# A change to a kernel

A Trainium2 kernel in Tile for eight cores. Each change is traced through the code before it is run; then its result is given, and at the end why.

## The inputs

From the reference program:

~~~python
D_MODEL = 2048
BATCH = 1
SEQ = 256
DEPTH = 2
EPS = 1e-6
A_WIDTH = D_MODEL // 2
A_BLOCKS = 8
A_BLOCK = A_WIDTH // A_BLOCKS
A_CONV = 4
LRU_C = 8.0
B_WIDTH = D_MODEL // 2
B_HEAD = 64
B_HEADS = B_WIDTH // B_HEAD
B_DECAY_RANK = 64
B_AAA_RANK = 64
B_GATE_RANK = 160
B_PROJ = 3 * B_WIDTH + B_DECAY_RANK + B_AAA_RANK + B_GATE_RANK
B_SPLITS = (B_WIDTH, 2 * B_WIDTH, 3 * B_WIDTH, 3 * B_WIDTH + B_DECAY_RANK, 3 * B_WIDTH + B_DECAY_RANK + B_AAA_RANK)
B_LN_EPS = 64e-5
EVEN_IN = 2 * A_WIDTH + B_PROJ
C_WIDTH = 2 * D_MODEL
C_HEADS = 8
C_HEAD = C_WIDTH // C_HEADS
C_QKV_BLOCK = 4
C_CONV = 4
C_CHUNK = 64
D_FF = 5632
FFN_CONV = 3
N_EVEN = (DEPTH + 1) // 2
N_ODD = DEPTH // 2
kernel_name = 'hybrid_rglru_rwkv7_mlstm_convffn'
~~~

The reference program's inputs, by name, type and shape, before any split over the cores:

~~~text
x: bfloat16 [1, 256, 2048]
even_norm: bfloat16 [1, 2048]
even_w_in: bfloat16 [1, 2048, 5408]
a_conv_w: bfloat16 [1, 4, 1024]
a_conv_b: bfloat16 [1, 1024]
a_w_r: bfloat16 [1, 8, 128, 128]
a_b_r: bfloat16 [1, 1024]
a_w_i: bfloat16 [1, 8, 128, 128]
a_b_i: bfloat16 [1, 1024]
a_lambda: bfloat16 [1, 1024]
b_mu: bfloat16 [1, 3360]
b_w0: bfloat16 [1, 1024]
b_w_up: bfloat16 [1, 64, 1024]
b_a0: bfloat16 [1, 1024]
b_a_up: bfloat16 [1, 64, 1024]
b_g_up: bfloat16 [1, 160, 1024]
b_k_k: bfloat16 [1, 1024]
b_k_a: bfloat16 [1, 1024]
b_r_k: bfloat16 [1, 16, 64]
b_ln_w: bfloat16 [1, 1024]
b_ln_b: bfloat16 [1, 1024]
even_w_out: bfloat16 [1, 2048, 2048]
odd_norm: bfloat16 [1, 2048]
odd_w_in: bfloat16 [1, 2048, 8192]
c_conv_w: bfloat16 [1, 4, 4096]
c_conv_b: bfloat16 [1, 4096]
c_w_q: bfloat16 [1, 1024, 4, 4]
c_w_k: bfloat16 [1, 1024, 4, 4]
c_w_v: bfloat16 [1, 1024, 4, 4]
c_w_if: bfloat16 [1, 3, 4096, 16]
c_b_if: bfloat16 [1, 16]
c_ln_w: bfloat16 [1, 4096]
c_skip: bfloat16 [1, 4096]
odd_w_out: bfloat16 [1, 4096, 2048]
ffn_norm: bfloat16 [2, 2048]
ffn_w_gate: bfloat16 [2, 2048, 5632]
ffn_w_up: bfloat16 [2, 2048, 5632]
ffn_conv_w: bfloat16 [2, 3, 5632]
ffn_conv_b: bfloat16 [2, 5632]
ffn_w_down: bfloat16 [2, 5632, 2048]
final_norm: bfloat16 [2048]
~~~

## The kernel

This version passes the check below. Parts that the changes do not touch are left out, as marked.

~~~python
from contextlib import ExitStack
import concourse.bass as bass
from concourse import mybir
from concourse.masks import make_identity
BF = mybir.dt.bfloat16
F32 = mybir.dt.float32
A = mybir.AluOpType
AF = mybir.ActivationFunctionType
ALL = ("core_a", "core_b", "hbm")
G8 = [list(range(8))]
DECAY = 0.6065306597126334
def input_shard_spec():
# ... lines 13 to 26 left out
class K:
# ... lines 28 to 39 left out
    def constants(self, P):
# ... lines 41 to 43 left out
        nc.gpsimd.affine_select(out=self.sel4[:], in_=self.sel4[:], pattern=[[-4, 32]], compare_op=A.is_ge, fill=0.0,
                                base=0, channel_multiplier=1)
        nc.gpsimd.affine_select(out=self.sel4[:], in_=self.sel4[:], pattern=[[4, 32]], compare_op=A.is_ge, fill=0.0,
                                base=3, channel_multiplier=-1)
        self.rmseps = P.tile([128, 1], F32, name="rmseps")
        nc.vector.memset(self.rmseps[:], 1e-6)
        self.idf = P.tile([128, 128], F32, name="idf")
        make_identity(nc, self.idf[:])
        self.idb = P.tile([128, 128], BF, name="idb")
        nc.vector.tensor_copy(out=self.idb[:], in_=self.idf[:])
        self.onesb = P.tile([128, 128], BF, name="onesb")
        nc.vector.memset(self.onesb[:], 1.0)
        self.mhalf = P.tile([128, 2], F32, name="mhalf")
        nc.vector.memset(self.mhalf[:], -0.5)
        self.mhalf4 = P.tile([128, 2, 2], F32, name="mhalf4")
        nc.vector.memset(self.mhalf4[:], -0.5)
        self.lneps = P.tile([128, 1], F32, name="lneps")
        nc.vector.memset(self.lneps[:], 64e-5)
        self.onesf = P.tile([128, 128], F32, name="onesf")
        nc.vector.memset(self.onesf[:], 1.0)
        self.zerof = P.tile([128, 128], F32, name="zerof")
        nc.vector.memset(self.zerof[:], 0.0)
    def masks(self, P, behind):
        nc = self.nc
        self.tri = P.tile([128, 128], F32, name="tri")
        nc.vector.memset(self.tri[:], 1.0)
        i_ = nc.gpsimd.affine_select(out=self.tri[:], in_=self.tri[:], pattern=[[1, 128]],
                                compare_op=A.is_ge, fill=0.0, base=0, channel_multiplier=-1)
        self.after(i_, behind)
        self.cmask = P.tile([128, 128], F32, name="cmask")
        nc.vector.memset(self.cmask[:], 0.0)
        i_ = nc.gpsimd.affine_select(out=self.cmask[:], in_=self.cmask[:], pattern=[[1, 128]],
                                compare_op=A.is_ge, fill=-1e30, base=0, channel_multiplier=-1)
        self.after(i_, behind)
    def e_masks(self, E, behind):
        nc = self.nc
        V, Q = nc.vector, nc.gpsimd
        self.blk = E.tile([128, 128], BF, name="blk")
        V.memset(self.blk[:], 0.0)
        V.memset(self.blk[0:64, 0:64], 1.0)
        V.memset(self.blk[64:128, 64:128], 1.0)
        self.m3 = E.tile([128, 3, 128], BF, name="m3")
        V.memset(self.m3[:], 1.0)
        for i in range(3):
            i_ = Q.affine_select(out=self.m3[:, i, :], in_=self.m3[:, i, :], pattern=[[1, 128]],
# ... lines 89 to 92 left out
        i_ = Q.affine_select(out=low[:], in_=low[:], pattern=[[-1, 128]], compare_op=A.is_gt, fill=0.0, base=0,
                             channel_multiplier=1)
# ... lines 95 to 107 left out
        V.tensor_mul(out=self.mT[:, 0, :], in0=dg[:, 0, :], in1=self.m3[:, 1, :])
        V.tensor_copy(out=self.mL[:, 0, :], in_=dg[:, 0, :])
# ... lines 110 to 113 left out
    def rows_to_cols(self, P, rows, n, name):
        nc = self.nc
        ps = self.sm.tile([128, n], BF, name="pcol", tag="sm")
        nc.tensor.transpose(ps[:], rows[0:n, :], self.idb[0:n, 0:n])
# ... lines 118 to 120 left out
    def load_params(self, P):
# ... lines 122 to 157 left out
        def rest(behind):
# ... lines 159 to 161 left out
            put("aconv", ins["a_conv_w"][0], 4)
# ... lines 163 to 170 left out
    def load_params2(self, P, E):
# ... lines 172 to 182 left out
        sq = lambda ap: ap.rearrange("(k p) -> k p", p=128)
# ... lines 184 to 202 left out
        put("c_skip", sq(ins["c_skip"][0, :]), 4)
        self.lwrow = P.tile([128, 512], BF, name="lwrow")
        dma(self.lwrow[:], ins["c_ln_w"][0:1, :].to_broadcast([128, 512]))
        put("odd_norm", sq(ins["odd_norm"][0, :]), 2)
        put("ffn_norm1", sq(ins["ffn_norm"][1, :]), 2)
        cb = P.tile([4, 128], BF, name="cbrow")
        dma(cb[:], sq(ins["c_conv_b"][0, :]))
        bif = P.tile([128, 16], BF, name="bif")
        dma(bif[:], ins["c_b_if"][0:1, :].to_broadcast([128, 16]))
        self.fing = P.tile([128, 256], BF, name="fing")
        dma(self.fing[:], ins["final_norm"][:].unsqueeze(0).to_broadcast([128, 256]))
# ... lines 214 to 229 left out
    def even(self, P, E):
        nc, ins, tc = self.nc, self.ins, self.tc
        pid = self.pids
        mm, sm = self.mm, self.sm
        V, S, T, Q = nc.vector, nc.scalar, nc.tensor, nc.gpsimd
        def f32(name, shape=(128, 256), tag=None):
            return E.tile(list(shape), F32, name=name, tag=tag or name)
# ... lines 237 to 255 left out
        pw = sm.tile([128, 4, 128], F32, name="pw", tag="sm")
        self.warm(pw, 8)
# ... lines 258 to 260 left out
        D = lambda i: dv[:, i:i + 1]
# ... lines 262 to 265 left out
        S.activation(out=junk[:], in_=xw[:], func=AF.Square, accum_out=ss[:])
        pt = sm.tile([128, 4, 128], BF, name="pt", tag="sm")
        for j in range(4):
            T.transpose(pt[:, j, :], xw[:, j * 128:(j + 1) * 128], self.idb[:])
        pss = sm.tile([128, 32], F32, name="pss", tag="sm")
        T.matmul(pss[:], ss[:].to_broadcast([128, 128]), self.sel4[:], start=True, stop=True)
        pw = sm.tile([128, 4, 128], F32, name="pw2", tag="sm")
        self.warm(pw, 4)
        rbo = E.tile([128, 32], F32, name="rbo")
        S.activation(out=rbo[:], in_=pss[:], func=AF.Ln, scale=1.0 / 2048, bias=self.rmseps[:, 0:1])
        rbi = S.activation(out=rbo[:], in_=rbo[:], func=AF.Exp, scale=-0.5)
        hg = E.tile([128, 16, 32], F32, name="hg")
        V.tensor_mul(out=hg[:].rearrange("p (s j) t -> p j s t", s=4),
                     in0=pt[:].rearrange("p j (t s) -> p j s t", s=4),
                     in1=p0[:, 0:16].rearrange("p (s j) -> p j s", s=4).unsqueeze(3).to_broadcast([128, 4, 4, 32]))
        hTo = bf("hTo", (128, 512))
        hTi = V.tensor_mul(out=hTo[:].rearrange("p (k t) -> p k t", k=16), in0=hg[:],
                     in1=rbo[:].unsqueeze(1).to_broadcast([128, 16, 32]))
# ... lines 284 to 290 left out
        V.tensor_copy(out=lr0[:], in_=pl0[:])
# ... lines 292 to 299 left out
        V.tensor_copy(out=lrp[:, 0:32], in_=plr[:, 0, :])
# ... lines 301 to 306 left out
        V.tensor_scalar(out=dv[:, 0:6], in0=pc[:, m0:m0 + 6], scalar1=-1.0, scalar2=1.0, op0=A.mult, op1=A.add)
        c1 = lambda k: pc[:, col[k]:col[k] + 1]
        for i, k in ((8, "b_w0"), (9, "b_a0"), (10, "b_k_a")):
            V.tensor_scalar_mul(D(i), c1(k), 0.5)
        V.tensor_scalar(out=D(11), in0=D(10), scalar1=-1.0, scalar2=1.0, op0=A.mult, op1=A.add)
        pw = sm.tile([128, 4, 128], F32, name="pw3", tag="sm")
        self.warm(pw, 4)
        lam = p0[:, 16:17]
        self.after(S.activation(out=D(12), in_=lam, func=AF.Abs), rbi)
        S.activation(out=D(13), in_=D(12), func=AF.Exp, scale=-1.0)
        S.activation(out=D(14), in_=D(13), func=AF.Ln, bias=1.0)
        S.activation(out=D(19), in_=D(14), func=AF.Tanh)
        V.tensor_scalar(out=D(15), in0=lam, scalar1=-1.0, scalar2=0.0, op0=A.mult, op1=A.max)
        V.tensor_add(out=D(16), in0=D(15), in1=D(14))
        V.tensor_scalar_mul(D(17), D(16), -4.0)
        V.tensor_scalar_mul(D(18), D(16), 4.0)
# ... lines 323 to 334 left out
        pK, pR, pV = [mm.tile([128, 256], F32, name=f"p{n_}", tag="mm") for n_ in "KRV"]
        prj = project(pK[:], 416)
        def mixl(name, b, mi, n=128, behind=None, behind2=None):
# ... lines 338 to 340 left out
            i_ = S.activation(out=dst, in_=src, func=AF.Copy, scale=dv[0:n, mi:mi + 1])
# ... lines 342 to 344 left out
            j_ = V.scalar_tensor_tensor(out=dst[:, :, 1:32], in0=src[:, :, 0:31], scalar=mu, in1=dst[:, :, 1:32],
                                        op0=A.mult, op1=A.add)
            if behind2 is not None:
                self.after(j_, behind2)
            j_ = V.scalar_tensor_tensor(out=dst[:, 1:8, 0], in0=src[:, 0:7, 31], scalar=mu, in1=dst[:, 1:8, 0],
                                        op0=A.mult, op1=A.add)
# ... lines 351 to 353 left out
        def mix(name, ps, mi, n=128, behind=None, behind2=None):
            t = f32("mx_" + name)
            i_ = S.activation(out=t[0:n], in_=ps, func=AF.Copy, scale=dv[0:n, mi:mi + 1])
            if behind is not None:
                self.after(i_, behind)
            j_ = V.scalar_tensor_tensor(out=t[0:n, 1:256], in0=ps[:, 0:255], scalar=pc[0:n, m0 + mi:m0 + mi + 1],
                                        in1=t[0:n, 1:256], op0=A.mult, op1=A.add)
# ... lines 361 to 366 left out
        S.activation(out=lo0[0:64], in_=l0[0:64], func=AF.Tanh)
        V.tensor_copy(out=lo0[64:128], in_=l0[64:128])
        zps = sm.tile([128, 256], F32, name="zps", tag="sm")
        i_ = T.matmul(zps[:], lora0[0:64, :], lo0[0:64, :], start=True, stop=True)
        self.after(i_, prj)
        aps = sm.tile([128, 256], F32, name="aps", tag="sm")
        i_ = T.matmul(aps[:], lora0[64:128, :], lo0[64:128, :], start=True, stop=True)
# ... lines 374 to 376 left out
        S.activation(out=kx2[:], in_=k[:], func=AF.Square, scale=c1("b_k_k"))
        thw = f32("thw")
        S.activation(out=thw[:], in_=zps[:], func=AF.Tanh, scale=0.5, bias=D(8))
        tha = f32("tha")
        thai = S.activation(out=tha[:], in_=aps[:], func=AF.Tanh, scale=0.5, bias=D(9))
        lw = f32("lw")
        V.tensor_scalar(out=lw[:], in0=thw[:], scalar1=-0.5 * DECAY, scalar2=-0.5 * DECAY, op0=A.mult, op1=A.add)
        L = f32("L", (128, 257))
        V.memset(L[:, 0:1], 0.0)
        scan = V.tensor_tensor_scan(out=L[:, 1:257], data0=self.onesf[:, 0:1].to_broadcast([128, 256]), data1=lw[:],
                             initial=0.0, op0=A.mult, op1=A.add)
# ... lines 388 to 390 left out
        for c in range(2):
            i_ = T.matmul(kps[:, c, :], kx2[:, c * 128:(c + 1) * 128], self.blk[:, 0:128:64], start=True, stop=True)
# ... lines 393 to 396 left out
        knp = Q.tensor_tensor(out=knt[:], in0=knt[:], in1=self.mhalf4[:], op=A.pow)
        kne = f32("kne", (128, 2, 128), "lw2t")
        i_ = V.tensor_copy(out=kne[:].rearrange("p c (h k) -> p (c h) k", h=2),
                           in_=knt[:].rearrange("p c h -> p (c h)").unsqueeze(2).to_broadcast([128, 4, 64]))
# ... lines 401 to 407 left out
        kf = f32("kf")
        i_ = Q.tensor_scalar(out=kf[:], in0=tha[:], scalar1=D(10), scalar2=D(11), op0=A.mult, op1=A.add)
        self.after(i_, knp)
        kfi = Q.tensor_mul(out=kf[:], in0=kf[:], in1=k[:])
# ... lines 412 to 414 left out
        gup0, gup1 = bf("gup0", (128, 128)), bf("gup1", (32, 128))
# ... lines 416 to 418 left out
        pdma(gup0[:], ins["b_g_up"][0, 0:128, :])
        pdma(gup1[:], ins["b_g_up"][0, 128:160, :])
# ... lines 421 to 425 left out
        for c in range(2):
            S.activation(out=Ep[:, c, :], in_=L[:, c * 128:c * 128 + 129], func=AF.Exp, bias=nlm[:, c:c + 1])
            S.activation(out=Em[:, c, :], in_=L[:, c * 128 + 1:c * 128 + 129], func=AF.Exp, scale=-1.0,
                         bias=L[:, c * 128 + 64:c * 128 + 65])
        gm = f32("gm", (128, 1))
        gmi = S.activation(out=gm[:], in_=L[:, 192:193], func=AF.Exp, bias=nlm[:, 0:1])
        kk = f32("kk")
        V.scalar_tensor_tensor(out=kk[:], in0=k[:], scalar=c1("b_k_k"), in1=kn[:].rearrange("p c t -> p (c t)"),
                               op0=A.mult, op1=A.mult)
# ... lines 435 to 439 left out
        V.scalar_tensor_tensor(out=tb[:], in0=tha[:], scalar=1.0, in1=kk[:], op0=A.add, op1=A.mult)
        bti = V.scalar_tensor_tensor(out=bt[:], in0=v2(tb), scalar=0.5, in1=Em[:], op0=A.mult, op1=A.mult)
        V.tensor_mul(out=AR[:, :, 1, :], in0=v2(r), in1=Ep[:, :, 1:129])
        kti = V.tensor_mul(out=kt_[:], in0=v2(kf), in1=Em[:])
        self.after(kti, bti)
        l1 = mixl("l1", 1, 4, behind=gmi, behind2=kti)
        hs = [slice(0, 64), slice(64, 128)]
        graw = bf("graw", (128, 2, 2, 4, 128))
        glt = bf("glt", (128, 2, 2, 128))
        pg = {}
        for h in range(2):
            ps = sm.tile([128, 2, 128], F32, name="gramt", tag="sm")
            for c in range(2):
                T.matmul(ps[:, c, :], AR[hs[h], c, 0, :], bt[hs[h], c, :], start=True, stop=True)
            (S.copy if h == 0 else V.tensor_copy)(out=glt[:, h], in_=ps[:])
        for c in range(2):
            for h in range(2):
                ps = sm.tile([128, 2, 128], F32, name="gram", tag="sm")
                i_ = T.matmul(ps[:], bt[hs[h], c, :], AR[hs[h], c, :, :], start=True, stop=True)
                if h == 0:
                    S.copy(out=graw[:, c, h, 0:2], in_=ps[:])
                elif c == 0:
                    V.tensor_copy(out=graw[:, c, h, 0:2], in_=ps[:])
                g11, gri = ps, i_
        for h in range(2):
            ps = mm.tile([128, 2, 2, 128], F32, name="gramk", tag="mm")
            for c in range(2):
                i_ = T.matmul(ps[:, c], kt_[hs[h], c, :], AR[hs[h], c, :, :], start=True, stop=True)
                self.after(i_, gri)
            S.copy(out=graw[:, :, h, 2:4, :], in_=ps[:])
        gri = i_
        adiag = bf("adiag", (128, 4, 128))
        XTs, Xs = [None, None], [None, None]
        idb2 = self.idb[:].unsqueeze(1).to_broadcast([128, 2, 128])
        loT = [bf(f"loT{c}", (128, 2, 3, 128)) for c in range(2)]
        lo = [bf(f"lo{c}", (128, 2, 3, 128)) for c in range(2)]
        def mbc(m, l):
            return m[:, l, :].unsqueeze(1).to_broadcast([128, 2, 128])
        for c in range(2):
            X = E.tile([128, 2, 128], BF, name=f"X{c}", bufs=2)
            XT = E.tile([128, 2, 128], BF, name=f"XT{c}", bufs=2)
            if c == 1:
                self.after(V.tensor_copy(out=graw[:, 1, 1, 0:2], in_=g11[:]), xti)
            V.tensor_mul(out=XT[:], in0=graw[:, c, :, 0, :], in1=mbc(self.mT, 0))
            xti = V.tensor_add(out=XT[:], in0=XT[:], in1=idb2)
            V.tensor_mul(out=lo[c][:, :, 0, :], in0=glt[:, :, c, :], in1=mbc(self.mL, 1))
            self.after(V.tensor_mul(out=X[:], in0=glt[:, :, c, :], in1=mbc(self.mL, 0)), xti)
            xi = V.tensor_add(out=X[:], in0=X[:], in1=idb2)
            Xs[c], XTs[c] = X, XT
        v = mix("v", pV[:], 2, behind=gmi, behind2=xi)
        vb = bf("vb")
        for l in (1, 2):
            for c in range(2):
                Q.tensor_mul(out=lo[c][:, :, l, :], in0=glt[:, :, c, :], in1=mbc(self.mL, l + 1))
        pA = mm.tile([128, 2, 256], F32, name="pA", tag="pa", bufs=1)
# ... lines 495 to 504 left out
        for l in range(3):
            pT, pTT, Ts, TTs, S2s, Zs = [], [], [], [], [], []
            for c in range(2):
                a = sm.tile([128, 2, 128], F32, name="slT", tag="sm")
                b = sm.tile([128, 2, 128], F32, name="slTT", tag="sm")
                for h in range(2):
                    T.matmul(a[:, h, :], XTs[c][:, h, :], lo[c][:, h, l, :], start=True, stop=True)
                for h in range(2):
                    pe = T.matmul(b[:, h, :], lo[c][:, h, l, :], XTs[c][:, h, :], start=True, stop=True)
                Tc, TT = bf(f"T{c}", (128, 2, 128)), bf(f"TT{c}", (128, 2, 128))
                V.tensor_copy(out=Tc[:], in_=a[:])
                S.copy(out=TT[:], in_=b[:])
                Ts.append(Tc)
                TTs.append(TT)
            if l < 2:
                fill(pe, 5)
            else:
                pri = mm.tile([128, 2, 256], F32, name="pri", tag="mm")
                T.matmul(pri[:, 0, :], wri[:, 0, :], xcb[:], start=True, stop=True)
                T.matmul(pri[:, 1, :], wri[:, 1, :], xcb[:], start=True, stop=True)
# ... lines 525 to 535 stand in the diff
                             skip_group_check=True)
                T.matmul(a[:], self.idb[:], idb2, start=True, stop=False, skip_group_check=True)
                for h in range(2):
                    pe = T.matmul(a[:, h, :], Ts[c][:, h, :], TTs[c][:, h, :], start=False, stop=True,
# ... lines 540 to 546 stand in the diff
                fill(pe, 5)
            else:
                tq = f32("tq", (128, 256), "tha")
                self.after(S.activation(out=tq[:], in_=thr[:], func=AF.Tanh, scale=D(18), bias=D(18)), zi)
                aa = f32("aa", (128, 256), "mx_l2")
                aai = S.activation(out=aa[:], in_=thr[:], func=AF.Exp, scale=D(17), bias=D(17))
                self.after(aai, zi)
# ... lines 554 to 567 stand in the diff
                for h in range(2):
                    T.matmul(b[:, h, :], Zs[c][:, h, :], S2s[c][:, h, :], start=True, stop=True)
                V.tensor_copy(out=XT[:], in_=b[:])
                if l < 2:
                    X = E.tile([128, 2, 128], BF, name=f"X{c}", bufs=2)
                    a = sm.tile([128, 2, 128], F32, name="slX", tag="sm")
                    for h in range(2):
                        pe = T.matmul(a[:, h, :], S2s[c][:, h, :], Zs[c][:, h, :], start=True, stop=True)
                    last = S.copy(out=X[:], in_=a[:])
                    Xs[c] = X
                XTs[c] = XT
            if l < 2:
                fill(pe, 2)
            if l == 0:
                pc3 = self.pc3 = self.rows_to_cols(P, self.pr3, self.pn3, "pc3")
# ... lines 583 to 609 stand in the diff
                ga = f32("ga")
                V.tensor_copy(out=ga[:], in_=pA[:, 1, :])
                pcv = mm.tile([128, 256], F32, name="pcv", tag="mm")
                for j in range(4):
                    T.matmul(pcv[:], adiag[:, j, :], xb[:, j:j + 256], start=(j == 0), stop=(j == 3))
                xcb, xc = bf("xcb"), f32("xc")
                S.activation(out=xcb[:], in_=pcv[:], func=AF.Identity, bias=C("a_conv_b"))
                S.activation(out=xc[:], in_=pcv[:], func=AF.Identity, bias=C("a_conv_b"))
                g1 = f32("g1", (128, 256), "lw")
                Q.tensor_mul(out=g1[:], in0=ga[:], in1=ga[:])
                Q.tensor_scalar(out=g1[:], in0=g1[:], scalar1=0.044715, scalar2=1.0, op0=A.mult, op1=A.add)
                Q.tensor_mul(out=g1[:], in0=g1[:], in1=ga[:])
                ps = sm.tile([128, 2, 128], BF, name="ptb", tag="sm")
                T.transpose(ps[:, 0, :], bt[:, 0, :], self.idb[:])
                T.transpose(ps[:, 1, :], kt_[:, 0, :], self.idb[:])
                BK = bf("BK", (128, 2, 128))
                S.copy(out=BK[:], in_=ps[:])
                ps = sm.tile([128, 128], BF, name="pat", tag="sm")
                T.transpose(ps[:], AR[:, 1, 0, :], self.idb[:])
                At = bf("At", (128, 128))
                S.copy(out=At[:], in_=ps[:])
                ps = sm.tile([128, 2, 128], BF, name="ptv", tag="sm")
                for c in range(2):
                    T.transpose(ps[:, c, :], vb[:, c * 128:(c + 1) * 128], self.idb[:])
                Vt = bf("Vt", (128, 2, 128))
                V.tensor_copy(out=Vt[:], in_=ps[:])
                Rv = bf("Rv", (128, 2, 2, 64))
                for c in range(2):
                    ps = mm.tile([128, 2, 64], F32, name="rps", tag="mm")
# ... lines 639 to 651 stand in the diff
        ps = sm.tile([128, 2, 64], F32, name="ups", tag="sm")
# ... lines 653 to 687 stand in the diff
        paya = P.tile([128, 256], BF, name="ypaya")
        V.scalar_tensor_tensor(out=paya[:], in0=hh[:], scalar=0.5, in1=g1[:], op0=A.mult, op1=A.mult)
        self.gather(self.yg[:, 0], paya[:], "s0")
        yps1 = mm.tile([128, 2, 64], F32, name="yps1", tag="mm")
        for h in range(2):
            T.matmul(yps1[:, h, :], Gs[1][:, h, 2, :], Vt[:, 1, hs[h]], start=(h == 0), stop=False,
                     skip_group_check=True)
# ... lines 695 to 701 stand in the diff
        for c, yps in enumerate((yps0, yps1)):
            for h in range(2):
# ... lines 704 to 711 stand in the diff
        for c, yps in enumerate((yps0, yps1)):
            yn = E.tile([128, 2, 64], BF, name="yn", bufs=2)
            for h in range(2):
                if c == 0:
                    V.tensor_scalar(out=yn[:, h, :], in0=yps[:, h, :], scalar1=mv[:, c, h, 0:1],
                                    scalar2=rr[:, c, h:h + 1], op0=A.subtract, op1=A.mult)
                else:
                    S.activation(out=yn[:, h, :], in_=yps[:, h, :], func=AF.Identity, scale=rr[:, c, h:h + 1],
                                 bias=nb[:, h:h + 1])
            cs = slice(c * 128, (c + 1) * 128)
            pt = sm.tile([128, 128], BF, name="pty", tag="sm")
            T.transpose(pt[:], yn[:].rearrange("p h v -> p (h v)"), self.idb[:])
            yy = E.tile([128, 128], F32, name="yy", bufs=2)
            V.scalar_tensor_tensor(out=yy[:], in0=pt[:], scalar=C("b_ln_w"), in1=bon[:, cs], op0=A.mult, op1=A.add)
            V.scalar_tensor_tensor(out=payb[:, cs], in0=yy[:], scalar=C("b_ln_b"), in1=gT[:, cs], op0=A.add,
# ... lines 727 to 789 left out
    def residual(self, h, ps, gcol, name):
        nc = self.nc
        V, S, T = nc.vector, nc.scalar, nc.tensor
        x = self.xres[:, :, h * 128:(h + 1) * 128]
        V.tensor_add(out=x, in0=ps, in1=x)
        sq = self.O.tile([128, 2, 128], BF, name=f"sq{h}", tag=f"sq{h}")
        S.activation(out=sq[:], in_=x, func=AF.Square)
# ... lines 797 to 800 left out
        def send():
            p = self.sm.tile([128, 1], F32, name="pss", tag="sm")
            for ct in range(2):
                T.matmul(p[:], sq[:, ct, :], self.onesb[:, 0:1], start=(ct == 0), stop=(ct == 1))
            S.copy(out=pay[:, 128:129], in_=p[:])
# ... lines 806 to 809 left out
    def rstd(self, h, e):
        nc = self.nc
        r = self.O.tile([128, 1], F32, name=f"rstd{h}")
        self.last = nc.vector.tensor_reduce(out=r[:], in_=e[:, :, 128], op=A.add, axis=mybir.AxisListType.X)
        nc.vector.tensor_scalar(out=r[:], in0=r[:], scalar1=1.0 / 2048, scalar2=1e-6, op0=A.mult, op1=A.add)
        self.lastpow = nc.gpsimd.tensor_tensor(out=r[:], in0=r[:], in1=self.mhalf[:, 0:1], op=A.pow)
        return r
    def rstd_row(self, h, r):
        nc = self.nc
        ps = self.sm.tile([128, 128], F32, name="prb", tag="sm")
        nc.tensor.matmul(ps[:], r[:, 0:1].to_broadcast([128, 128]), self.idf[:], start=True, stop=True)
        rb = self.O.tile([128, 128], F32, name=f"rb{h}")
        nc.scalar.copy(out=rb[:], in_=ps[:])
# ... lines 823 to 825 left out
    def own(self):
        P, T, S = self.P, self.nc.tensor, self.nc.scalar
        self.xres = P.tile([128, 2, 256], F32, name="xres")
        pt = self.sm.tile([128, 2, 256], BF, name="pxo", tag="sm")
        for c in range(2):
            for ct in range(2):
                T.transpose(pt[:, ct, c * 128:(c + 1) * 128], self.xo[:, c, ct * 128:(ct + 1) * 128], self.idb[:])
        S.copy(out=self.xres[:], in_=pt[:])
        self.pc2 = self.rows_to_cols(P, self.pr2, self.pn2, "pc2")
    def even_out(self):
        T = self.nc.tensor
        pw = self.mm.tile([128, 4, 128], F32, name="pw6", tag="mm")
        self.warm(pw, 2)
        self.own()
        pw = self.mm.tile([128, 4, 128], F32, name="pw5", tag="mm")
        self.warm(pw, 2)
        ps = self.mm.tile([128, 2, 256], F32, name="peo", tag="mm")
# ... lines 843 to 847 left out
        def part(h, ct):
            hs = slice(h * 128, (h + 1) * 128)
            for kt in range(8):
                T.matmul(ps[:, ct, hs], self.wout[:, 8 + kt, ct * 128:(ct + 1) * 128], self.yg[:, 1, kt, hs],
# ... lines 852 to 855 left out
    def warm(self, ps, n):
        return [self.nc.tensor.matmul(ps[:], self.onesb[:], self.onesb[:].unsqueeze(1).to_broadcast([128, 4, 128]),
                                      start=True, stop=True, skip_group_check=True) for _ in range(n)]
    def ffn_up(self, h, part, idle=0):
        nc, O = self.nc, self.O
        V, S, T, Q = nc.vector, nc.scalar, nc.tensor, nc.gpsimd
# ... lines 862 to 864 left out
        ps = self.mm.tile([128, 4, 128], F32, name=f"pg{part}", tag="mm")
        self.warm(ps, idle)
# ... lines 867 to 884 left out
        rbn = lambda n, w: rb[0:n, :].unsqueeze(1).to_broadcast([n, w, 128])
        fw = self.fw[l]
        def conv(js, n):
            for j in js:
                S.activation(out=c[0:n, j, :], in_=gb[0:n, j, 2:130], func=AF.Identity, scale=fw[0:n, 2, j:j + 1],
                             bias=fw[0:n, 3, j:j + 1])
                for i in range(2):
                    V.scalar_tensor_tensor(out=c[0:n, j, :], in0=gb[0:n, j, i:i + 128], scalar=fw[0:n, i, j:j + 1],
                                           in1=c[0:n, j, :], op0=A.mult, op1=A.add)
            js = slice(js[0], js[-1] + 1)
            S.activation(out=th[0:n, js, :], in_=c[0:n, js, :], func=AF.Tanh)
            V.scalar_tensor_tensor(out=c[0:n, js, :], in0=th[0:n, js, :], scalar=1.0, in1=c[0:n, js, :], op0=A.add,
# ... lines 897 to 910 left out
    def ffn_down(self, h, q):
# ... lines 912 to 916 left out
        ps = self.mm.tile([128, 4, 128], F32, name="pd", tag="mm")
# ... lines 918 to 923 left out
        if q % 2 == 0:
            nc.scalar.copy(out=dst, in_=src)
# ... lines 926 to 930 left out
    def ffn_reduce(self, h, gcol):
        er, T = self.fs[h]["er"], self.nc.tensor
        ps = self.sm.tile([128, 2, 128], F32, name="pred", tag="sm")
        for r in range(8):
            T.matmul(ps[:].rearrange("p a b -> p (a b)"), self.idb[:], er[:, r, :], start=(r == 0), stop=(r == 7))
        return self.residual(h, ps[:], gcol, "f")
    def mlstm_setup(self, P):
        nc, ins = self.nc, self.ins
        V, S, T, Q = nc.vector, nc.scalar, nc.tensor, nc.gpsimd
# ... lines 940 to 944 left out
        B(Q.affine_select(out=mk[:], in_=mk[:], pattern=[[-4, 32]], compare_op=A.is_ge, fill=0.0, base=0,
                        channel_multiplier=1))
        B(Q.affine_select(out=mk[:], in_=mk[:], pattern=[[4, 32]], compare_op=A.is_ge, fill=0.0, base=3,
                        channel_multiplier=-1))
# ... lines 949 to 953 left out
        for i in range(3):
            for t in range(4):
                B(Q.tensor_tensor(out=bd[:, i, t, :].rearrange("p (g j) -> p g j", j=4),
                                in0=mk[:].unsqueeze(2).to_broadcast([128, 32, 4]),
                                in1=wq[:, i, t, :].unsqueeze(1).to_broadcast([128, 32, 4]), op=A.mult))
        self.bd = bd
        bdt = self.O.tile([128, 3, 4, 128], BF, name="bdt", tag="ex1")
        for i in range(3):
            ps = self.sm.tile([128, 4, 128], BF, name="pbd", tag="sm")
            for t in range(4):
                T.transpose(ps[:, t, :], bd[:, i, t, :], self.idb[:])
            S.copy(out=bdt[:, i], in_=ps[:])
# ... lines 966 to 976 left out
        for i in range(4):
            for j in range(4):
                c0 = col[f"cconv{i}"] + j
                B(Q.tensor_scalar(out=self.cdiag[:, i, j, :], in0=self.idb[:], scalar1=pc[:, c0:c0 + 1], scalar2=0.5,
                                op0=A.mult, op1=A.mult))
        for j in range(4):
            c0 = col["c_skip"] + j
            B(Q.tensor_scalar(out=self.sdiag[:, j, :], in0=self.idb[:], scalar1=pc[:, c0:c0 + 1], scalar2=0.5,
# ... lines 985 to 988 left out
        B(Q.tensor_copy(out=self.sel4[:], in_=self.idb[0:4, 0:4].unsqueeze(2).to_broadcast([4, 4, 128])))
# ... lines 990 to 993 left out
        V = self.nc.vector
# ... lines 995 to 1004 left out
    def ml_x(self, h, e):
        nc, O = self.nc, self.O
        V, T, Q = nc.vector, nc.tensor, nc.gpsimd
        f = self.fs[h] = dict(e=e)
        r = self.rstd(h, e)
        px = self.mm.tile([128, 4, 128], F32, name="pxm", tag="mm")
# ... lines 1011 to 1016 left out
        f["rb4"] = f["rb"][:].unsqueeze(1).to_broadcast([128, 4, 128])
# ... lines 1018 to 1022 left out
        V.tensor_tensor(out=xm[:, :, 3:131], in0=px[:], in1=f["rb4"], op=A.mult)
    def ml_z(self, h, part):
        nc, O, f = self.nc, self.O, self.fs[h]
        V, S, T = nc.vector, nc.scalar, nc.tensor
        if part == 0:
            f["pz"] = self.mm.tile([128, 4, 128], F32, name="pz", tag="mm")
# ... lines 1029 to 1032 left out
    def ml_silu(self, h):
        nc, O, f = self.nc, self.O, self.fs[h]
        V, S, Q = nc.vector, nc.scalar, nc.gpsimd
        zb = f["zb"] = O.tile([128, 4, 128], F32, name=f"zb{h}", tag=f"cv{h}")
        i_ = V.tensor_tensor(out=zb[:], in0=f["pz"][:], in1=f["rb4"], op=A.mult)
# ... lines 1038 to 1040 left out
        f["ztanh"] = S.activation(out=th[:], in_=zb[:], func=AF.Tanh, scale=0.5)
        V.scalar_tensor_tensor(out=zb[:], in0=th[:], scalar=1.0, in1=zb[:], op0=A.add, op1=A.mult)
    def ml_conv(self, h):
        nc, O, f = self.nc, self.O, self.fs[h]
        V, S, T = nc.vector, nc.scalar, nc.tensor
        xm = f["xm"]
        c = self.mm.tile([128, 4, 128], F32, name="pcv", tag="mm")
# ... lines 1048 to 1053 left out
        S.activation(out=th[:], in_=c[:], func=AF.Tanh)
        xc = f["xc"] = O.tile([128, 4, 128], BF, name=f"xc{h}")
        f["xci"] = V.scalar_tensor_tensor(out=xc[:], in0=th[:], scalar=1.0, in1=c[:], op0=A.add, op1=A.mult)
    def ml_gates(self, h):
        nc, O, f = self.nc, self.O, self.fs[h]
        V, S, T = nc.vector, nc.scalar, nc.tensor
# ... lines 1060 to 1066 left out
        f["gpi"] = V.tensor_tensor(out=gp[:], in0=pg[:].rearrange("p (f s) -> p s f", f=2),
                                   in1=self.bif[:].rearrange("p (f s) -> p s f", f=2), op=A.add)
        f["ge"] = O.tile([128, 8, 2], F32, name=f"ge{h}")
        self.alltoall(f["ge"][:], gp[:], f"s{h}")
    def ml_qkv(self, h):
        nc, O, f = self.nc, self.O, self.fs[h]
        V, S, T, Q = nc.vector, nc.scalar, nc.tensor, nc.gpsimd
        xm, xc, mm = f["xm"], f["xc"], self.mm
        pq = mm.tile([128, 4, 128], F32, name="pq", tag="mm")
        pk = mm.tile([128, 4, 128], F32, name="pk", tag="mm")
# ... lines 1077 to 1082 left out
        S.copy(out=qT[:], in_=pq[:])
        f["kTi"] = S.copy(out=kT[:], in_=pk[:])
        pv = mm.tile([128, 4, 128], F32, name="pv", tag="mm")
# ... lines 1086 to 1088 left out
        S.copy(out=Vt[:], in_=pv[:].rearrange("p a b -> p (a b)"))
    def after(self, a, b):
        self.tc.add_manual_dep(a.ins, b.ins.name,
                               mybir.DependencyInfo(mybir.DependencyClass.NoSync, mybir.DependencyReason.DATA),
                               reason="issue order")
    def ml_a(self, h):
        nc, O, f = self.nc, self.O, self.fs[h]
        V, S, T, Q = nc.vector, nc.scalar, nc.tensor, nc.gpsimd
        sm, ge = self.sm, f["ge"]
# ... lines 1098 to 1100 left out
        i_ = V.tensor_reduce(out=gc[:], in_=ge[:].rearrange("p r f -> p f r"), op=A.add, axis=mybir.AxisListType.X)
        t = f["t"] = O.tile([128, 8], F32, name=f"gt{h}")
        V.scalar_tensor_tensor(out=t[:, 0:1], in0=gc[:, 1:2], scalar=-1.0, in1=gc[:, 1:2], op0=A.mult, op1=A.min)
        i_ = S.activation(out=t[:, 1:2], in_=t[:, 0:1], func=AF.Exp)
        self.after(i_, pre)
        ln = S.activation(out=t[:, 2:3], in_=t[:, 1:2], func=AF.Ln, bias=1.0)
# ... lines 1107 to 1115 left out
        V.tensor_copy(out=bc[:, 0:1], in_=pb[:])
        V.tensor_sub(out=bc[:, 1:2], in0=gc[:, 0:1], in1=bc[:, 0:1])
# ... lines 1118 to 1124 left out
    def ml_a2(self, h):
        nc, O, f = self.nc, self.O, self.fs[h]
        V, S, T, Q = nc.vector, nc.scalar, nc.tensor, nc.gpsimd
        ac, t, bc, Ps = f["ac"], f["t"], f["bc"], f["psc"]
        pr = self.mm.tile([128, 128], F32, name="prow", tag="mm")
        T.matmul(pr[:], ac.to_broadcast([128, 128]), self.idf[:], start=True, stop=True)
        m = f["m"] = O.tile([128, 128], F32, name=f"mrow{h}")
        V.tensor_tensor_scan(out=m[:], data0=self.zerof[:], data1=pr[:],
                             initial=(0.0 if h == 0 else self.fs[0]["m"][:, 127:128]), op0=A.add, op1=A.max)
        rt = O.tile([128, 128], F32, name=f"rt{h}")
        V.scalar_tensor_tensor(out=rt[:], in0=m[:], scalar=-1.0, in1=self.cmask[:], op0=A.mult, op1=A.add)
        Pm = f["P"] = []
        for c_ in range(h + 1):
            ex = O.tile([128, 128], F32, name=f"ex{h}{c_}")
            if c_ == h:
                S.activation(out=ex[:], in_=rt[:], func=AF.Exp, bias=ac)
            else:
                S.activation(out=ex[:], in_=m[:], func=AF.Exp, scale=-1.0, bias=self.fs[c_]["ac"])
# ... lines 1143 to 1147 left out
        V.scalar_tensor_tensor(out=junk[:], in0=m[:], scalar=1.0, in1=self.idf[:], op0=A.mult, op1=A.mult,
                               accum_out=t[:, 4:5])
        V.tensor_add(out=t[:, 5:6], in0=t[:, 4:5], in1=bc[:, 0:1])
        S.activation(out=t[:, 6:7], in_=t[:, 5:6], func=AF.Exp, scale=-1.0)
    def ml_b(self, h):
        nc, O, f = self.nc, self.O, self.fs[h]
        V, S, T, Q = nc.vector, nc.scalar, nc.tensor, nc.gpsimd
# ... lines 1155 to 1158 left out
        pn = self.mm.tile([128, 512], F32, name="pnum", tag="mm")
# ... lines 1160 to 1162 left out
        V.tensor_copy(out=d[:, 6:7], in_=pd[:])
        V.scalar_tensor_tensor(out=d[:, 0:1], in0=d[:, 6:7], scalar=-1.0, in1=d[:, 6:7], op0=A.mult, op1=A.max)
        V.tensor_max(out=d[:, 0:1], in0=d[:, 0:1], in1=t[:, 6:7])
        i_ = V.scalar_tensor_tensor(out=d[:, 1:2], in0=d[:, 0:1], scalar=4e-6, in1=d[:, 0:1], op0=A.mult, op1=A.mult)
        st = O.tile([128, 6], F32, name=f"mst{h}")
        self.after(V.bn_stats(out=st[:], in_=pn[:]), i_)
        V.bn_aggr(out=d[:, 2:4], in_=st[:])
        i_ = V.scalar_tensor_tensor(out=d[:, 4:5], in0=d[:, 3:4], scalar=4.0, in1=d[:, 1:2], op0=A.mult, op1=A.add)
        f["pow"] = Q.tensor_tensor(out=d[:, 5:6], in0=d[:, 4:5], in1=self.mhalf[:, 0:1], op=A.pow)
        f["d"], f["pn"], f["d4"] = d, pn, i_
    def ml_b2(self, h):
        O, f, V = self.O, self.fs[h], self.nc.vector
        d, pn, i_ = f["d"], f["pn"], f["d4"]
# ... lines 1176 to 1179 left out
        dd = f["dd"] = O.tile([128, 2, 128], BF, name=f"dd{h}", tag=f"sq{h}")
        i_ = V.tensor_scalar(out=dd[:, 0, :], in0=self.idf[:], scalar1=d[:, 5:6], scalar2=None, op0=A.mult)
        if h == 1:
            self.after(i_, f["hni"])
        V.scalar_tensor_tensor(out=dd[:, 1, :], in0=self.idf[:], scalar=d[:, 5:6], in1=dd[:, 0, :], op0=A.mult,
                               op1=A.subtract)
    def ml_c(self, h):
        nc, O, f = self.nc, self.O, self.fs[h]
        V, T = nc.vector, nc.tensor
# ... lines 1189 to 1197 left out
        V.tensor_mul(out=pay[:].rearrange("p (a b) -> p a b", a=4), in0=pt[:], in1=f["zb"][:])
        f["eh"] = O.tile([128, 8, 512], BF, name=f"hg{h}", tag=f"ex{h}")
        self.gather(f["eh"][:], pay[:], f"s{h}")
    def ml_out(self, h, ct):
        f, T = self.fs[h], self.nc.tensor
        if ct == 0:
            f["po"] = self.mm.tile([128, 2, 128], F32, name="pmo", tag="mm")
# ... lines 1205 to 1207 left out
    def final_reduce(self, h):
        nc, O, er = self.nc, self.O, self.fs[h]["er"]
        V, S, T = nc.vector, nc.scalar, nc.tensor
# ... lines 1211 to 1215 left out
        for r in range(8):
            for ct in range(2):
                cs = slice(ct * 128, (ct + 1) * 128)
                T.matmul(ps[:, cs], er[:, r, cs], self.idb[:], start=False, stop=(r == 7), skip_group_check=True)
        pay = O.tile([128, 129], F32, name=f"xpay{h}")
        junk = O.tile([128, 256], BF, name=f"sq{h}", tag=f"sq{h}")
        S.activation(out=junk[:], in_=ps[:], func=AF.Square, accum_out=pay[:, 128:129])
        V.tensor_mul(out=pay[:].bitcast(BF)[:, 0:256], in0=ps[:], in1=self.fing[:])
# ... lines 1224 to 1226 left out
    def final(self, h, e):
        nc, O = self.nc, self.O
        V, S, T = nc.vector, nc.scalar, nc.tensor
        r = self.rstd(h, e)
        o = O.tile([128, 8, 256], BF, name=f"fo{h}", tag=f"pay{h}")
        for q, (r0, r1) in enumerate(((0, 3), (3, 6), (6, 8))):
# ... lines 1233 to 1236 left out
            else:
                S.activation(out=dst, in_=src, func=AF.Copy, scale=r[:, 0:1])
            (nc.sync if q < 2 else nc.scalar).dma_start(
                out=self.out[0, h * 128:(h + 1) * 128, r0 * 256:r1 * 256], in_=dst.rearrange("p a b -> p (a b)"))
    def run(self):
# ... lines 1242 to 1244 left out
        with ExitStack() as ctx:
# ... lines 1246 to 1249 left out
            with ExitStack() as ec:
                self.mm = ec.enter_context(tc.psum_pool(name="mm", bufs=3))
                self.sm = ec.enter_context(tc.psum_pool(name="sm", bufs=4))
                E = ec.enter_context(tc.sbuf_pool(name="even", bufs=1))
# ... lines 1254 to 1257 left out
            self.mm = ctx.enter_context(tc.psum_pool(name="mm2", bufs=5, reuse_waits="tile"))
            self.sm = ctx.enter_context(tc.psum_pool(name="sm2", bufs=3, reuse_waits="tile"))
            O = self.O = ctx.enter_context(tc.sbuf_pool(name="later", bufs=1, reuse_waits="tile"))
# ... lines 1261 to 1320 left out
    def ffn(self, l, x0, second, gcol, P=None):
# ... lines 1322 to 1351 left out
~~~

## The check

Each version is built for the chip and then run in the instruction-level simulator with its race detector on. The run must end, and the outputs must be finite and agree with the reference within bounds. A version can fail by a data race, a semaphore race, a deadlock, NaN or inf, wrong values, a read of memory that it has not written, or a refusal by the build. The simulator fills memory that was never written with NaN and refuses most reads of bytes that still belong to an earlier tile. Tile gives a tile its slot at its first write; tiles of one tag take their slots in the order in which the code first writes them, while other ready work may be reordered; a deadlock over slots is found when the kernel is built.

## Change 1, to the kernel above

~~~diff
--- before.py
+++ after.py
@@ -525,11 +525,11 @@
                 thr, thi = f32("thr", (128, 256), "mx_l0"), f32("thi", (128, 256), "mx_l1")
                 i_ = S.activation(out=thr[:], in_=pri[:, 0, :], func=AF.Tanh, scale=0.5, bias=D(6))
                 self.after(i_, last)
-                S.activation(out=thi[:], in_=pri[:, 1, :], func=AF.Tanh, scale=0.5, bias=D(7))
             for c in range(2):
                 a = mm.tile([128, 2, 128], F32, name="slS", tag="pa" if c == 1 and l > 1 else "mm",
                             bufs=1 if c == 1 and l > 1 else 3)
-                b = mm.tile([128, 2, 128], F32, name="slZ", tag="mm")
+                b = (sm.tile([128, 2, 128], F32, name="slZ", tag="sm") if c == 1 and l > 1 else
+                     mm.tile([128, 2, 128], F32, name="slZ", tag="mm"))
                 T.matmul(b[:], self.idb[:], Xs[c][:], start=True, stop=False, skip_group_check=True)
                 for h in range(2):
                     T.matmul(b[:, h, :], TTs[c][:, h, :], Xs[c][:, h, :], start=False, stop=True,
@@ -540,7 +540,10 @@
                                   skip_group_check=True)
                 S2, Z = bf(f"S2{c}", (128, 2, 128)), bf(f"Z{c}", (128, 2, 128))
                 zi = S.copy(out=Z[:], in_=b[:])
-                V.tensor_copy(out=S2[:], in_=a[:])
+                if l > 1 and c == 0:
+                    thii = S.activation(out=thi[:], in_=pri[:, 1, :], func=AF.Tanh, scale=0.5, bias=D(7))
+                    self.after(thii, zi)
+                s2i = V.tensor_copy(out=S2[:], in_=a[:])
                 S2s.append(S2)
                 Zs.append(Z)
             if l < 2:
@@ -554,14 +557,9 @@
                 i_ = S.activation(out=g1[:], in_=g1[:], func=AF.Tanh, scale=0.7978845608028654)
                 self.after(i_, aai)
                 a2 = f32("a2", (128, 256), "rbe")
-                V.tensor_mul(out=a2[:], in0=aa[:], in1=aa[:])
-                V.scalar_tensor_tensor(out=a2[:], in0=a2[:], scalar=1.0, in1=tq[:], op0=A.add, op1=A.mult)
-                V.tensor_scalar_max(a2[:], a2[:], 1e-19)
                 ix = f32("ix", (128, 256), "lw2t")
                 V.scalar_tensor_tensor(out=ix[:], in0=thi[:], scalar=1.0, in1=xc[:], op0=A.add, op1=A.mult)
                 sqb = i_
-                Q.tensor_scalar(out=g1[:], in0=g1[:], scalar1=1.0, scalar2=None, op0=A.add)
-                Q.tensor_mul(out=g1[:], in0=g1[:], in1=ga[:])
             for c in range(2):
                 XT = E.tile([128, 2, 128], BF, name=f"XT{c}", bufs=2)
                 b = sm.tile([128, 2, 128], F32, name="slXT", tag="sm")
@@ -583,27 +581,31 @@
                 C = lambda k, i=0: pc3[:, col[k] + i:col[k] + i + 1]
                 for i, k_ in ((6, "a_b_r"), (7, "a_b_i")):
                     V.tensor_scalar_mul(D(i), C(k_), 0.5)
-                for j in range(4):
+                vbi = Q.tensor_copy(out=vb[:], in_=v[:])
+                for j in (2, 3):
                     adi = Q.tensor_scalar(out=adiag[:, j, :], in0=self.idb[:], scalar1=C("aconv", j), scalar2=None,
                                           op0=A.mult)
-                vbi = Q.tensor_copy(out=vb[:], in_=v[:])
-                self.after(vbi, adi)
+                    self.after(adi, vbi)
+                for j in (0, 1):
+                    i_ = V.tensor_scalar(out=adiag[:, j, :], in0=self.idb[:], scalar1=C("aconv", j), scalar2=None,
+                                         op0=A.mult)
+                    self.after(i_, s2i)
                 l2 = mixl("l2", 2, 5, 32, behind=last)
                 sg0, sg1 = bf("sg0"), bf("sg1")
                 for (sg, l, n) in ((sg0, l1, 128), (sg1, l2, 32)):
                     S.activation(out=l[0:n], in_=l[0:n], func=AF.Tanh, scale=0.5)
                     i_ = Q.tensor_scalar(out=sg[0:n], in0=l[0:n], scalar1=0.5, scalar2=0.5, op0=A.mult, op1=A.add)
-                    self.after(i_, vbi)
+                    self.after(i_, adi)
                 Gs = []
                 for c in range(2):
                     g = bf(f"G{c}", (128, 2, 3, 128))
-                    i_ = Q.tensor_mul(out=g[:, :, 1, :], in0=graw[:, c, :, 2, :], in1=mbc(self.m3, 1))
-                    self.after(i_, adi)
-                    Q.tensor_mul(out=g[:, :, 0, :], in0=graw[:, c, :, 1, :], in1=mbc(self.m3, 0))
-                    Q.tensor_mul(out=g[:, :, 2, :], in0=graw[:, c, :, 3, :], in1=mbc(self.m3, 2))
                     Gs.append(g)
+                for (l_, i_) in ((1, 2), (2, 3), (0, 1)):
+                    for c in range(2):
+                        gi = Q.tensor_mul(out=Gs[c][:, :, l_, :], in0=graw[:, c, :, i_, :], in1=mbc(self.m3, l_))
+                        self.after(gi, adi)
                 rk0, rk = f32("rk0", (128, 256), "mx_k"), bf("rk")
-                self.after(Q.tensor_mul(out=rk0[:], in0=r[:], in1=kf[:]), vbi)
+                self.after(Q.tensor_mul(out=rk0[:], in0=r[:], in1=kf[:]), gi)
                 Q.tensor_scalar(out=rk[:], in0=rk0[:], scalar1=C("b_r_k"), scalar2=None, op0=A.mult)
             if l == 1:
                 S.copy(out=xb[:, 3:259], in_=pA[:, 0, :])
@@ -639,13 +641,6 @@
                     for h in range(2):
                         T.matmul(ps[:, h, :], Gs[c][:, h, 1, :], Vt[:, c, hs[h]], start=True, stop=True)
                     (S.copy if c == 0 else V.tensor_copy)(out=Rv[:, c], in_=ps[:])
-        gps = sm.tile([128, 256], F32, name="gps", tag="sm")
-        T.matmul(gps[:], gup0[:], sg0[:], start=True, stop=False)
-        T.matmul(gps[:], gup1[:], sg1[0:32, :], start=False, stop=True)
-        bps = sm.tile([128, 256], F32, name="bps", tag="sm")
-        T.matmul(bps[:], self.blk[:], rk[:], start=True, stop=True)
-        bon = f32("bon", (128, 256), "thw")
-        bi = V.tensor_mul(out=bon[:], in0=bps[:], in1=v[:])
         SA = bf("SA", (128, 128))
         V.memset(SA[:], 0.0)
         U0 = bf("U0", (128, 2, 64))
@@ -653,35 +648,50 @@
         for h in range(2):
             T.matmul(ps[:, h, :], XTs[0][:, h, :], Rv[:, 0, h, :], start=True, stop=True)
         u0i = V.tensor_copy(out=U0[:], in_=ps[:])
-        self.after(u0i, bi)
+        am = V.tensor_mul(out=a2[:], in0=aa[:], in1=aa[:])
+        self.after(am, u0i)
+        am = V.scalar_tensor_tensor(out=a2[:], in0=a2[:], scalar=1.0, in1=tq[:], op0=A.add, op1=A.mult)
+        pwi = Q.tensor_scalar(out=a2[:], in0=a2[:], scalar1=1e-19, scalar2=0.5, op0=A.max, op1=A.pow)
+        g1i = Q.tensor_scalar(out=g1[:], in0=g1[:], scalar1=1.0, scalar2=None, op0=A.add)
+        self.after(pwi, g1i)
+        self.after(Q.tensor_mul(out=g1[:], in0=g1[:], in1=ga[:]), pwi)
         zu = sm.tile([128, 2, 2, 64], F32, name="zups", tag="sm")
         for h in range(2):
             T.matmul(zu[:, 0, h, :], XTs[1][:, h, :], At[:, hs[h]], start=True, stop=True)
-            T.matmul(zu[:, 1, h, :], XTs[1][:, h, :], Rv[:, 1, h, :], start=True, stop=True)
+            zi = T.matmul(zu[:, 1, h, :], XTs[1][:, h, :], Rv[:, 1, h, :], start=True, stop=True)
         ZU = bf("ZU", (128, 2, 2, 64))
         zui = S.copy(out=ZU[:], in_=zu[:])
         self.after(zui, sqb)
-        sq = S.activation(out=a2[:], in_=a2[:], func=AF.Sqrt)
-        self.after(sq, zui)
-        gT = f32("gT")
-        self.after(S.copy(out=gT[:], in_=gps[:]), sq)
         sps = sm.tile([128, 64], F32, name="sps", tag="sm")
         for h in range(2):
             T.matmul(sps[hs[h], :], BK[:, 1, hs[h]], Vt[:, 0, hs[h]], start=True, stop=False)
             T.matmul(sps[hs[h], :], BK[:, 0, hs[h]], U0[:, h, :], start=False, stop=True)
-        for h in range(2):
-            V.tensor_scalar_mul(SA[hs[h], hs[h]], sps[hs[h], :], gm[hs[h], 0:1])
+        sai = V.tensor_scalar_mul(SA[hs[0], hs[0]], sps[hs[0], :], gm[hs[0], 0:1])
+        self.after(sai, am)
+        sai2 = S.activation(out=SA[hs[1], hs[1]], in_=sps[hs[1], :], func=AF.Copy, scale=gm[hs[1], 0:1])
+        self.after(sai2, zui)
         yps0 = mm.tile([128, 2, 64], F32, name="yps0", tag="mm")
         for h in range(2):
             T.matmul(yps0[:, h, :], Gs[0][:, h, 2, :], Vt[:, 0, hs[h]], start=True, stop=False)
             T.matmul(yps0[:, h, :], Gs[0][:, h, 0, :], U0[:, h, :], start=False, stop=True)
         qps = sm.tile([128, 128], F32, name="qps", tag="sm")
         for h in range(2):
-            T.matmul(qps[hs[h], :], ZU[:, 0, h, :], Gs[1][:, h, 0, :], start=True, stop=True)
+            qi = T.matmul(qps[hs[h], :], ZU[:, 0, h, :], Gs[1][:, h, 0, :], start=True, stop=True)
         QT = bf("QT", (128, 128))
         qti = V.tensor_add(out=QT[:], in0=qps[:], in1=AR[:, 1, 1, :])
+        self.after(qti, sai)
+        gps = sm.tile([128, 256], F32, name="gps", tag="sm")
+        self.after(T.matmul(gps[:], gup0[:], sg0[:], start=True, stop=False), zi)
+        T.matmul(gps[:], gup1[:], sg1[0:32, :], start=False, stop=True)
+        bps = sm.tile([128, 256], F32, name="bps", tag="sm")
+        self.after(T.matmul(bps[:], self.blk[:], rk[:], start=True, stop=True), zi)
+        bon = f32("bon", (128, 256), "thw")
+        bi = V.tensor_mul(out=bon[:], in0=bps[:], in1=v[:])
+        self.after(bi, qti)
+        gT = f32("gT")
+        self.after(S.copy(out=gT[:], in_=gps[:]), sai2)
         i_ = V.scalar_tensor_tensor(out=ix[:], in0=ix[:], scalar=0.5, in1=a2[:], op0=A.mult, op1=A.mult)
-        self.after(i_, u0i)
+        self.after(i_, qti)
         hh = f32("hh", (128, 256), "xb2")
         i_ = V.tensor_tensor_scan(out=hh[:], data0=aa[:], data1=ix[:], initial=0.0, op0=A.mult, op1=A.add)
         self.after(i_, qti)
@@ -695,7 +705,7 @@
             T.matmul(yps1[:, h, :], Gs[1][:, h, 0, :], ZU[:, 1, h, :], start=False, stop=False, skip_group_check=True)
         y1i = T.matmul(yps1[:].rearrange("p h v -> p (h v)"), QT[:], SA[:], start=False, stop=True, skip_group_check=True)
         pw = sm.tile([128, 4, 128], F32, name="pw4", tag="sm")
-        for i_ in self.warm(pw, 7):
+        for i_ in self.warm(pw, 4):
             self.after(i_, y1i)
         mv = E.tile([128, 2, 2, 2], F32, name="mv")
         rr = E.tile([128, 2, 2], F32, name="rr")
@@ -704,8 +714,7 @@
                 st = E.tile([128, 6], F32, name="st", bufs=2)
                 V.bn_stats(out=st[:], in_=yps[:, h, :])
                 V.bn_aggr(out=mv[:, c, h, :], in_=st[:])
-        S.activation(out=rr[:], in_=mv[:, :, :, 1], func=AF.Sqrt, bias=self.lneps[:, 0:1])
-        V.reciprocal(out=rr[:], in_=rr[:])
+        Q.tensor_scalar(out=rr[:], in0=mv[:, :, :, 1], scalar1=64e-5, scalar2=-0.5, op0=A.add, op1=A.pow)
         nb = E.tile([128, 2], F32, name="nb")
         V.scalar_tensor_tensor(out=nb[:], in0=mv[:, 1, :, 0], scalar=-1.0, in1=rr[:, 1, :], op0=A.mult, op1=A.mult)
         payb = P.tile([128, 256], BF, name="ypayb")
~~~

### Trace

1. Hunks in order.
 - 525: the `thi` activation leaves the `pri` block; `slZ` at `l > 1`, `c == 1` goes from tag "mm" to tag "sm".
 - 540: `thi` is written in the `c == 0` trip after `zi`; the `S2` copy gets the name `s2i`.
 - 554: three V ops on `a2` and two Q ops on `g1` leave.
 - 583: `vb` goes first on Q; `adiag` is split, j = 2, 3 on Q and j = 0, 1 on V; the `Gs` products are reordered; order edges change.
 - 639: `gps`, `bps`, `bon` leave.
 - 653: the `a2` and `g1` ops return, with pow on Q in place of Sqrt; `SA` half 1 goes to ScalarE; `gps`, `bps`, `bon`, `gT` return after `qps`.
 - 695: `warm` goes from 7 to 4.
 - 704: `rr` comes from one Q `tensor_scalar` with add and pow.

2. PSUM capacity. Tag "mm" has 3 banks, "pa" 1, "sm" 4, so 8 of 8 banks. The moved `slZ` is [128,2,128] F32, 1 KiB, inside one 2 KiB bank. No bank is added.

3. Does holding `pri` longer close a cycle over "mm"? At l = 2 the order of first writes is `pri`, `slZ` c = 0, `slS` c = 0, since `T.matmul(b[:], self.idb[:], Xs[c][:]...` comes before the one into `a`. That is exactly 3 slots. The earlier `rps` tiles (c = 0, 1) are freed by `(S.copy if c == 0 else V.tensor_copy)(out=Rv[:, c], in_=ps[:])`, which waits on nothing of l = 2. `thi` waits for `zi`, which needs only `slZ` c = 0. At c = 1, `slS` takes "pa" and `slZ` takes "sm", so no fourth "mm" tile is asked for while `pri` lives. The next "mm" tile is `yps0`, after all three have readers. This closes.

4. "sm" at l = 2: first writes are `slT`, `slTT` (c = 0), `slT`, `slTT` (c = 1), `slZ` (c = 1), `slXT` twice. `slZ` needs one of these freed, for example the first `slT`, which `V.tensor_copy(out=Tc[:], in_=a[:])` frees. `slZ` itself is freed by the `Z` copy, before the c = 1 `slXT` reads `Zs[1]`. No circle.

5. "sm" in the tail: the order is now `ups`, `zups`, `sps`, `qps`, `gps`, `bps`, `pw4`, then `pty`. With 4 slots `gps` needs one earlier release, for example `ups` by `u0i`; `bps` can use `zups` after `zui`; `pw4` can use `sps` after both `SA` writes. `pw4` is also ordered behind `y1i`, which already reads `SA`. `gps` is freed by `gT`, behind `sai2`; `bps` by `bi`, behind `qti`. Neither `sai2` nor `qti` needs `gps` or `bps`. No circle.

6. Order edges on V: `am` behind `u0i`, `sai` behind the second `am`, `qti` behind `sai`, `bi` and the `ix` product behind `qti`. Does `am` need something later? It reads `aa` and `tq`, ScalarE results ordered behind the c = 1 `zi` of the l = 2 trip, all earlier. On S: `zui` behind `sqb`, `sai2` behind `zui`, `gT` behind `sai2`. The data inputs are `zu`, `sps` and `gps`. Acyclic.

7. One edge points forward: `self.after(pwi, g1i)` makes the earlier-written `pwi` wait for `g1i`. Is that a cycle? `g1i` reads and writes only `g1`, whose producer is the Tanh on S; it does not touch `a2`. The later multiply waits for `pwi`, but `g1i` does not. Edges are drawn at compile time and ready work may be reordered, so `g1i` simply goes ahead. No cycle follows from the printed code.

8. `zi` is rebound: `zi = T.matmul(zu[:, 1, h, :]...` then serves `gps` and `bps`, both TensorE. The uses of the old `zi` (`thii`, `tq`, `aai`) were traced earlier in the code. `i_` becomes an integer in `for (l_, i_) in ((1, 2), (2, 3), (0, 1))`; the next printed use as an instruction reassigns it at `thr`. The inner `l` loop already rebinds `l`; the new loop uses `l_`, so `l` is not disturbed further.

9. `Gs` values: trip (1,2) gives slot 1 from graw 2 with mask 1; (2,3) slot 2 from graw 3 with mask 2; (0,1) slot 0 from graw 1 with mask 0. These match the three removed products. All six writes precede the `rps`, `yps0` and `qps` reads in the code, so Tile sees the dependencies.

10. `adiag`: slots 0..3 are each written once, before `T.matmul(pcv[:], adiag[:, j, :]...` at l = 1. `s2i` at l = 0 is the c = 1 copy, already traced. Two engines write disjoint slices; readers on T get waits from Tile.

11. `a2`: the first write is `am` (aa·aa), then (a2+1)·tq in place, then Q max 1e-19 and pow 0.5. The old chain was the same product, max 1e-19, Sqrt. The base is positive, so pow gives no NaN. `ix` reads after pow in code order. The tile's first write moves later, but no printed tile of tag "rbe" is written in between. `bon` under "thw" likewise still follows `lw`, the reader of `thw`.

12. `g1`: +1, then times `ga`, before `paya` reads it. The sequence is unchanged. `thi` is written before `ix` reads it at the `l > 1` block, and its tag "mx_l1" is used by the printed code in the same order as before.

13. `SA`: V memsets all, V writes block 0, S writes block 1 with `scale=gm[hs[1], 0:1]`, a [64,1] operand on the same partitions. Do V and S read one `sps` bank at once? The Trainium skill's PSUM page states that collisions are per bank and 32-partition quadrant, and partitions 0–63 and 64–127 share none; Tile also orders same-bank pairs. The memset comes before both in dependency order. Copy with a pointer scale is already used in `mix`.

14. `rr`: previously 1/sqrt(var + 64e-5); now (var + 64e-5)^-0.5. Input is `mv`, output `rr`, both in SBUF, so the rule on the Trainium skill's GPSIMD page that this engine cannot touch PSUM is kept; `a2` is in SBUF too. Is pow legal as a second scalar op on Q? The kernel runs pow there through `tensor_tensor`; for the two-op scalar form the Trainium skill does not say, so that legality remains the open point. Variance is non-negative, so the base is at least 64e-5.

15. `warm` with 4 matmuls writes a tile that nothing reads; only timing changes. The removed `sq` has no remaining printed reader.

16. Weighing. No fault follows from the printed lines. The riskiest access is `slZ` in "sm" together with the longer life of `pri`, closed by the "pa"/"sm" choice at c = 1 and by the `Tc` copy. Left over are the two-op pow on Q and the forward edge, neither with a shown conflict. The forecast is a pass.

Verdict before the run: it passes the check (chance of passing: 83 in 100).

### Result

The version was refused by the build.

~~~text
AssertionError: tensor_scalar on nc.gpsimd: op0=max and op1=pow must each be one of bypass, add, subtract, mult, max, min, is_equal, is_gt, is_ge, is_le, is_lt, the Pool engine's TENSOR_SCALAR op set (neuron-cc: NCC_IXCG966 "Instruction engine check failed (Pool)"; a bit-vector op pair is a Vector-engine-only form there, NCC_IBIR766). not_equal and the bit-vector ops run on nc.vector.tensor_scalar; divide, pow, mod and abs_max on neither engine's tensor_scalar
~~~

## Trying a fix

The build refuses a `tensor_scalar` on `nc.gpsimd` with `op0=max` and `op1=pow`. Those ops belong to `pwi = Q.tensor_scalar(... scalar1=1e-19, scalar2=0.5, op0=A.max, op1=A.pow)`, which change 1 added. Both ops must be in the Pool set; `max`, `add` and `mult` are, `pow` is not. Step 14 had left this form as the open point. The new `rr` line repeats the slip with `op0=A.add, op1=A.pow`; the build stopped before naming it. `nc.vector.tensor_scalar` refuses `pow` too. This repair keeps both powers on Q in an accepted form: `knp` already takes `pow` through `Q.tensor_tensor` with a tile of exponents. `mhalf4` fits `rr` exactly; `a2` needs an exponent of 0.5, so a one-column constant is added and broadcast. `max` and `add` stay on Q as single-op forms.

~~~diff
--- before.py
+++ after.py
@@ -56,4 +56,6 @@
         self.mhalf = P.tile([128, 2], F32, name="mhalf")
         nc.vector.memset(self.mhalf[:], -0.5)
+        self.phalf = P.tile([128, 1], F32, name="phalf")
+        nc.vector.memset(self.phalf[:], 0.5)
         self.mhalf4 = P.tile([128, 2, 2], F32, name="mhalf4")
         nc.vector.memset(self.mhalf4[:], -0.5)
@@ -652,7 +654,8 @@
         self.after(am, u0i)
         am = V.scalar_tensor_tensor(out=a2[:], in0=a2[:], scalar=1.0, in1=tq[:], op0=A.add, op1=A.mult)
-        pwi = Q.tensor_scalar(out=a2[:], in0=a2[:], scalar1=1e-19, scalar2=0.5, op0=A.max, op1=A.pow)
         g1i = Q.tensor_scalar(out=g1[:], in0=g1[:], scalar1=1.0, scalar2=None, op0=A.add)
-        self.after(pwi, g1i)
+        mxi = Q.tensor_scalar(out=a2[:], in0=a2[:], scalar1=1e-19, scalar2=None, op0=A.max)
+        self.after(mxi, g1i)
+        pwi = Q.tensor_tensor(out=a2[:], in0=a2[:], in1=self.phalf[:, 0:1].to_broadcast([128, 256]), op=A.pow)
         self.after(Q.tensor_mul(out=g1[:], in0=g1[:], in1=ga[:]), pwi)
         zu = sm.tile([128, 2, 2, 64], F32, name="zups", tag="sm")
@@ -715,5 +718,6 @@
                 V.bn_stats(out=st[:], in_=yps[:, h, :])
                 V.bn_aggr(out=mv[:, c, h, :], in_=st[:])
-        Q.tensor_scalar(out=rr[:], in0=mv[:, :, :, 1], scalar1=64e-5, scalar2=-0.5, op0=A.add, op1=A.pow)
+        Q.tensor_scalar(out=rr[:], in0=mv[:, :, :, 1], scalar1=64e-5, scalar2=None, op0=A.add)
+        Q.tensor_tensor(out=rr[:], in0=rr[:], in1=self.mhalf4[:], op=A.pow)
         nb = E.tile([128, 2], F32, name="nb")
         V.scalar_tensor_tensor(out=nb[:], in0=mv[:, 1, :, 0], scalar=-1.0, in1=rr[:, 1, :], op0=A.mult, op1=A.mult)
~~~

Both powers now use the `tensor_tensor` form that the passing kernel builds, and `max` and `add` are in the accepted set. The values stay those the change wanted, with positive bases. `phalf` adds 4 bytes of data per partition before padding, against the total of a pool not fully printed. The pow input with a zero step is new, though Q takes broadcasts for `bd`. Writing `g1i` first removes the forward edge. A hidden slot or ordering fault remains the main risk. Chance of passing: 85 in 100.

The patched version passed the check.

The run confirms that the build takes both powers as `tensor_tensor` on Q, the zero-step exponent included, and that the outputs agree; the patched version was not run on a chip. The patch cures the fault and keeps both powers on Q, giving up only the fused two-op form. Writing `g1i` first was never tested alone, so no run shows that the forward edge needed removing. No other place needs mending.

## Why change 1 failed

The deciding rule comes from the build's message: each op of a Pool `tensor_scalar` must be in its listed set, and membership belongs to the instruction form, so a power accepted in `tensor_tensor` proves nothing for it. Before the change these lines were safe because `V.tensor_scalar_max` took the floor, ScalarE took both roots by `AF.Sqrt`, and `V.reciprocal` inverted the second.

On a chip. The build refuses this version, so no program exists and nothing reaches a chip.

The trace in hindsight. Step 14 went wrong. It asked the right question, "Is pow legal as a second scalar op on Q?", and left it as "the open point". Step 16 then said "neither with a shown conflict" and forecast a pass, treating the absence of a rule as legality. Step 11 had taken the same form for `a2` and, of the pow itself, checked only that the base is positive.

Printed evidence pointed the other way. Every printed pow in the starting kernel is a `tensor_tensor` with an exponent tile: `knp` with `self.mhalf4[:]`, `self.lastpow` and `f["pow"]` with `self.mhalf[:, 0:1]`. The Q `tensor_scalar` lines whose ops are printed, apart from the two pow lines that the change adds, use only `mult` and `add`. That was a strong hint, though not the rule itself.

Step 1 noted "pow on Q in place of Sqrt" without separating the two instruction forms. Steps 3 to 6, on slots and order edges, agree with the run of the patched version, which keeps those lines. Step 7's forward edge is not in the patched version, so that run does not test it.

To carry over. When a change moves a power or other unusual ALU op into a `tensor_scalar` on GpSimd, as its first or its second op, check that exact op in that instruction form; a `tensor_tensor` with the same op elsewhere does not establish it, and exponent tiles kept for that purpose suggest the scalar form is refused.
